# A change to a kernel

A Trainium2 kernel in raw Bass. Each change is traced through the code before it is run; then its result is given, and at the end why.

## The inputs

From the reference program:

~~~python
D_MODEL = 1024
BATCH = 1
SEQ = 1024
DEPTH = 2
DEC_BATCH = 8
DEC_SEQ = 4
PAST_LEN = 1024
PAGE_SIZE = 128
N_SELF = DEPTH // 2
MLSTM_HEADS = 8
MLSTM_DK = D_MODEL // 16
MLSTM_DV = D_MODEL // 8
MLSTM_CHUNK = 128
SB_HEADS = 16
SB_HEAD_DIM = D_MODEL // SB_HEADS
SB_BLOCK = 128
SB_BIAS_INIT = -6.0
D_FF = 4 * D_MODEL
EPS = 1e-6
kernel_name = 'yoco_mlstm_stickbreak_step'
_drawn_inputs = setup_inputs
def setup_inputs(seed: int = 0) -> dict:
    key = jax.random.key(seed)
    ks = jax.random.split(key, 24)
    f32 = jnp.float32
    n_pages = PAST_LEN // PAGE_SIZE
    n_used = DEC_BATCH * n_pages
    n_phys = n_used + (n_used + 3) // 4
    n_cross = DEPTH - N_SELF
    in_a = 2 * MLSTM_HEADS * MLSTM_DK + 2 * MLSTM_HEADS * MLSTM_DV + 2 * MLSTM_HEADS
    sbw = SB_HEADS * SB_HEAD_DIM
    def nrm(k, shape, scale=1.0):
        return jax.random.normal(k, shape, f32) * scale
    def gain(k, shape):
        return 1.0 + 0.02 * jax.random.normal(k, shape, f32)
    page_table = jax.random.permutation(ks[7], n_phys)[:n_used].reshape(DEC_BATCH, n_pages).astype(jnp.int32)
    return {
        'x_prompt': nrm(ks[0], (BATCH, SEQ, D_MODEL)),
        'x_sample': nrm(ks[1], (DEC_BATCH, DEC_SEQ, D_MODEL)),
        'state_c': nrm(ks[2], (N_SELF, DEC_BATCH, MLSTM_HEADS, MLSTM_DK, MLSTM_DV), 0.1),
        'state_n': nrm(ks[3], (N_SELF, DEC_BATCH, MLSTM_HEADS, MLSTM_DK), 0.1),
        'state_m': nrm(ks[4], (N_SELF, DEC_BATCH, MLSTM_HEADS)),
        'cache_k': nrm(ks[5], (n_phys, PAGE_SIZE, SB_HEADS, SB_HEAD_DIM)),
        'cache_v': nrm(ks[6], (n_phys, PAGE_SIZE, SB_HEADS, SB_HEAD_DIM)),
        'page_table': page_table,
        'norm_mix': gain(ks[8], (DEPTH, D_MODEL)),
        'norm_mlp': gain(ks[9], (DEPTH, D_MODEL)),
        'w_in_a': nrm(ks[10], (N_SELF, D_MODEL, in_a), D_MODEL ** -0.5),
        'b_i': nrm(ks[11], (N_SELF, MLSTM_HEADS), 0.1),
        'b_f': 3.0 + 3.0 * jax.random.uniform(ks[12], (N_SELF, MLSTM_HEADS), f32),
        'head_norm_a': gain(ks[13], (N_SELF, MLSTM_HEADS, MLSTM_DV)),
        'w_out_a': nrm(ks[14], (N_SELF, MLSTM_HEADS * MLSTM_DV, D_MODEL), (MLSTM_HEADS * MLSTM_DV) ** -0.5),
        'norm_kv': gain(ks[15], (D_MODEL,)),
        'w_kv': nrm(ks[16], (D_MODEL, 2 * sbw), D_MODEL ** -0.5),
        'w_q_b': nrm(ks[17], (n_cross, D_MODEL, sbw), D_MODEL ** -0.5),
        'w_out_b': nrm(ks[18], (n_cross, sbw, D_MODEL), sbw ** -0.5),
        'sb_bias': SB_BIAS_INIT + 0.5 * jax.random.normal(ks[22], (n_cross, SB_HEADS), f32),
        'w_up': nrm(ks[19], (DEPTH, D_MODEL, D_FF), D_MODEL ** -0.5),
        'w_down': nrm(ks[20], (DEPTH, D_FF, D_MODEL), D_FF ** -0.5),
        'norm_final': gain(ks[21], (D_MODEL,)),
    }
def setup_inputs(seed=0):
    import zlib
    import numpy as np
    out = dict(_drawn_inputs(seed))
    spreads = {}
    factors = {'head_norm_a': 5.031,
     'norm_kv': 8.189,
     'norm_final': 7.521,
     'cache_k': 3.092,
     'norm_mlp': 3.968}
    for name, (base, spread) in spreads.items():
        noise = np.random.default_rng([zlib.crc32(name.encode()), seed]).standard_normal(out[name].shape)
        drawn = base * np.exp(spread * noise) if base else spread * noise
        out[name] = __import__('jax').numpy.asarray(drawn.astype(out[name].dtype))
    for name, factor in factors.items():
        out[name] = (out[name] * factor).astype(out[name].dtype)
    return out
~~~

## The kernel

This version passes the check below. Parts that the changes do not touch are left out, as marked.

~~~python
from contextlib import ExitStack
import concourse.bass as bass
from concourse import mybir
ALU = mybir.AluOpType
ACT = mybir.ActivationFunctionType
AX = mybir.AxisListType
F32 = mybir.dt.float32
F32R = mybir.dt.float32r
BF16 = mybir.dt.bfloat16
I32 = mybir.dt.int32
P = 128
D = 1024
# ... lines 13 to 25 left out
PAGE, NPG = 128, 8
# ... lines 27 to 44 left out
class Pipe:
# ... lines 46 to 53 left out
    def leave(self, trips):
        assert self.n - self.start == self.per, (self.n - self.start, self.per)
# ... lines 56 to 62 left out
def weight_turns(eng, stages, panel):
    n = tiles = before = 0
    for turns, panels in stages:
        per, per_tiles = len(panels), sum(x[1] for x in panels)
        assert per % 2 == 0 or (turns == 1 and panels is stages[-1][1])
# ... lines 68 to 74 left out
        before = panels[-1][1]
        if turns > 1:
            with eng.Fori(1, turns) as i:
                turn(i, before)
        n, tiles = n + per * turns, tiles + per_tiles * turns
# ... lines 80 to 106 left out
    def panel(i, n, in_slot, slot, tiles, src, gain=None):
# ... lines 108 to 116 left out
    for slot, (ap, _) in enumerate(head.panels):
# ... lines 118 to 121 left out
    for slot, (_, gain) in enumerate(head.panels):
# ... lines 123 to 136 left out
def dense_panel(pe, m, w, n, slot, before, x_ready=None):
# ... lines 138 to 143 left out
def dense_first(pe, m, w, n, slot, before, x, between=None, at=KT // 2, bank0=0):
# ... lines 145 to 148 left out
    for k in range(KT):
        if k == at and between is not None:
# ... lines 151 to 994 left out
                if x == 0 and p:
                    dve.wait_ge(num_in, 3 * p)
                    dve.wait_ge(state_out, 64 * p)
                for i, cb in enumerate(range(*TRIO_P[x])):
                    add = m.bank[7][:, i * DA:(i + 1) * DA]
                    if cb == 0:
                        dve.tensor_copy(C[:, 1, :], add).then_inc(c_ready, 1)
                    else:
                        dve.wait_ge(c_ready, NC * p + cb)
                        dve.scalar_tensor_tensor(out=C[:, cb + 1, :], in0=C[:, cb, :], scalar=decb[:, p, cb:cb + 1],
                                                 in1=add, op0=ALU.mult, op1=ALU.add).then_inc(c_ready, 1)
            def add_states_sample(p, x):
                dve.wait_ge(dcs_ready, 3 * p + x + 1)
                if x == 0:
                    dve.wait_ge(num_in, 3 * p + 3)
                for i, b in enumerate(range(*TRIO_S[x])):
                    last = dve.scalar_tensor_tensor(out=Cs[p % 2][:, b, :], in0=Cs[p % 2][:, b, :], scalar=decb[:, p, NC + b:NC + b + 1],
                                                    in1=m.bank[2][:, i * DA:(i + 1) * DA], op0=ALU.mult, op1=ALU.add)
                last.then_inc(cs_ready, 1)
            def sums(p):
                dve.wait_ge(num_out, 3 * p + 3)
                step(dve.scalar_tensor_tensor(out=den[:, :, :], in0=num[:, :, :, DV], scalar=-1.0, in1=num[:, :, :, DV],
                                              op0=ALU.mult, op1=ALU.max))
                step(dve.tensor_tensor(den[:, :, :], den[:, :, :], tokg[:, :, 64 + 2 * p:64 + 2 * p + 2].rearrange("p c h -> p h c"), ALU.max))
                step(dve.reciprocal(den[:, :, :], den[:, :, :]))
                step(dve.tensor_tensor(den2[:, :, :], den[:, :, :], den[:, :, :], ALU.mult))
                for h2 in range(2):
                    dve.wait_ge(sq_ready, 4 * p + 2 * h2 + 2)
                    dve.tensor_reduce(ss[:, h2, 0:NC], m.sq[h2][:, 0:SEQ].rearrange("p (c e) -> p c e", e=DV), AX.X, ALU.add)
                    step(dve.tensor_reduce(ss[0:NS, h2, NC:NB], sqs[:, h2:h2 + 1, :], AX.X, ALU.add))
                dve.tensor_tensor(ss[:, :, :], ss[:, :, :], den2[:, :, :], ALU.mult).then_inc(ss_ready, 1)
            def scale_heads(p):
                dve.wait_ge(r_ready, 2 * p + 2)
                step(dve.tensor_tensor(den[:, :, :], den[:, :, :], ss[:, :, :], ALU.mult))
                for h2 in range(2):
                    hv = num[:, h2, :, 0:DV]
                    dve.tensor_tensor(hv, hv, den[:, h2, :].unsqueeze(2).broadcast_to([P, NB, DV]), ALU.mult).then_inc(hn_ready, 1)
            def gate_out(x):
                _, p, (h2, g) = x
                b0, nb = GROUPS[g]
                dve.wait_ge(turned, TURN_NO[x] + 1)
                dve.wait_ge(o_ready, 2 * p + h2 + 1)
                t0, n = (b0 * P, nb * P) if b0 < NC else (SEQ, NS)
                gate = m.h[:, 2 * p + h2, t0:t0 + n]
                dve.scalar_tensor_tensor(out=gate, in0=m.bank[5 + TURN_NO[x] % 2][:, 0:n], scalar=ghead[:, 2 * p + h2:2 * p + h2 + 1],
                                         in1=gate, op0=ALU.mult, op1=ALU.mult).then_inc(turn_read_dve, 1)
            for p in range(HP + 1):
                if p:
                    sums(p - 1)
                if p == HP:
                    scale_heads(p - 1)
                for i, (x, fill) in enumerate(PLANS[p]):
                    if x[0] == "wsp":
                        weigh_queries(p, x[2])
                    elif x[0] == "scores":
                        if x[2] == 0:
                            weigh_keys(p)
                        weigh_scores(p, x[2])
                    elif x[0] == "dc":
                        add_states(p, x[2])
                    elif x[0] == "dcs":
                        add_states_sample(p, x[2])
                    elif x[0] == "out":
                        gate_out(x)
                    for t, part in fill:
                        if part == len(THIRDS) - 1:
                            read_out(tau_of(p, t))
                    if i == 4 and 0 < p < HP:
                        scale_heads(p - 1)
def mixer_b(nc, m, own):
    PAIRS = HB // 2
    GROUPS = [(0, 4), (4, 4), (8, 1)]
    SLOTS, RING = NC, 8
    PB, PAGES = 8, 2
    HALF = NPG // 2
    TILE_AT = [7, 6, 5, 4, 3, 2, 1, 0]
    CHUNKS = [[(512, (t + 1) * P), (0, 512)] if t >= 4 else [(0, (t + 1) * P)] for t in TILE_AT]
    CHUNK0 = [sum(len(x) for x in CHUNKS[:n]) for n in range(SLOTS + 1)]
    PACKS = [[(c, min(2, t + 1 - 2 * c)) for c in range(t // 2, -1, -1)] for t in TILE_AT]
    PACK0 = [sum(len(x) for x in PACKS[:n]) for n in range(SLOTS + 1)]
# ... lines 1075 to 1081 stand in the diff
    TILES = 3 * NT
    assert sum(THIRDS_AT) == TILES * len(THIRDS)
    EARLY, LAST = -2, SLOTS * PAIRS + 1
    def at(table, s, default=None):
        out = []
        for back in (-1, 0, 1):
            p, n = s // SLOTS - back, s % SLOTS + back * SLOTS
            if 0 <= p < PAIRS and n in table:
                out.append((p, table[n]))
        return out
    def turns_of(s):
        p, n = divmod(s, SLOTS)
        rows = [(kind, q, y) for q, kind in at(ROWS_AT, s) for y in range(3)]
        rows += [("new", q, g) for q, g in at(NEW_AT, s)]
        pages = [("page", p, (g, half, j)) for p, (g, half) in at(KEYS_AT, s) for j in range(SG)]
        last = s - PACK_AFTER
        packs = []
        if 0 <= last < SLOTS * PAIRS:
            p, n = divmod(last, SLOTS)
            packs = [("pack", p, (n, c)) for c in range(len(PACKS[n]))]
        sat = [("sat", p, (g, x)) for p, g in at(SAT_AT, s) for x in range(3)]
        out = []
        for i in range(max(len(pages), len(packs))):
            out += pages[i:i + 1] + packs[i:i + 1]
        return rows + out + sat + [("ys", p, g) for p, g in at(YS_AT, s)]
    TURNS = [x for s in range(EARLY, LAST) for x in turns_of(s)]
    TURN_NO = {x: i for i, x in enumerate(TURNS)}
    with ExitStack() as c:
        sb = own.tensor
        q, k = [sb(f"q{i}", [P, T]) for i in range(2)], [sb(f"k{i}", [P, T]) for i in range(2)]
        vst = sb("v_next", [P, T])
        krow, vrow = sb("k_rows", [P, NB, P]), [sb(f"v_rows{i}", [P, NB, P]) for i in range(2)]
        a = [sb(f"weights{i}", [P, 512]) for i in range(RING)]
        aT = [sb(f"weights_t{i}", [P, 512]) for i in range(2)]
        sticks = [m.sq[i] for i in range(2)]
        a_s, omb_s = sb("weights_sample", [P, T]), m.acc
        asT = sb("weights_sample_t", [P, NB, P])
        pages = [sb(f"pages{i}", [P, PAGES, P]) for i in range(PB)]
        kpT = [sb(f"page_keys_t{i}", [P, 512]) for i in range(SG)]
        qd = sb("q_sample", [P, SB, ROWS])
        ys = sb("y_sample_rows", [P, P])
        bias, nbias = sb("bias", [P, HB]), sb("minus_bias", [P, HB])
        sbias, nsbias = sb("bias_sample", [P, PAIRS]), sb("minus_bias_sample", [P, PAIRS])
        w, s = m.heads[2].w, m.heads[2].s
        spilled = m.heads[2].spilled
        landed, filled, chain = own.sem("b_landed"), own.sem("fills"), own.sem("dve_step")
        turned, turn_read = own.sem("turned"), own.sem("turn_read")
        stored_v, stored_k = own.sem("v_rows_stored"), own.sem("k_rows_stored")
        z_ready, gates_ready, scanned, a_ready = own.sem("z_ready"), own.sem("gates_ready"), own.sem("scanned"), own.sem("weights_ready")
        pv_ready, y_ok = own.sem("pv_ready"), own.sem("y_tile")
        page_in, v_used = [own.sem(f"pages_in{i}") for i in range(PB)], own.sem("value_pages_used")
        qd_ready, zs_done, gates_s = own.sem("q_sample_ready"), own.sem("zs_by_seq"), own.sem("gates_s_ready")
        scanned_s, as_ready = own.sem("scanned_s"), own.sem("weights_s_ready")
        pvs_done, ys_read, ys_ok = own.sem("pvs_by_seq"), own.sem("ys_rows_ready"), own.sem("ys_tile")
        wq_v = m.d["w_q_b"][0].rearrange("(k p) (m j) -> m p k j", p=P, j=P)
        wkv_v = m.d["w_kv"].rearrange("(k p) (m j) -> m p k j", p=P, j=P)
        panels = []
        for pp in range(PAIRS):
            panels += [(lambda i, pp=pp: wq_v[pp], NT, m.g_mix[1]),
                       (lambda i, pp=pp: wkv_v[pp], NT, m.g_kv),
                       (lambda i, pp=pp: wkv_v[pp + 8], NT, m.g_kv)]
        kp_d, vp_d = (x[0].rearrange("(c p) (q h) e -> q p c (h e)", p=P, h=2) for x in (m.d["k_prompt"], m.d["v_prompt"]))
        ks_d, vs_d = (x.rearrange("b t (q h) e -> q (b t) (h e)", h=2) for x in (m.d["k_sample"], m.d["v_sample"]))
        ck_d, cv_d = (x.rearrange("(b g) s (q h) e -> q b s g (h e)", b=2 * SB, h=2) for x in (m.k_pages, m.v_pages))
        block = c.enter_context(nc.Block())
        def hr(h2):
            return slice(h2 * DH, (h2 + 1) * DH)
        def quad(j):
            return slice(j * ROWS, (j + 1) * ROWS)
        QUARTERS = NPG // PAGES
        LOADS = 2 * SB * QUARTERS
        def load_of(l):
            p, x = divmod(l, LOADS)
            g, x = divmod(x, LOADS // 2)
            kind, x = divmod(x, LOADS // 4)
            if kind == 0:
                half, x = divmod(x, 2 * SG)
                j, part = divmod(x, 2)
                return p, "keys", g, 2 * half + part, j
            quarter, j = divmod(x, SG)
            return p, "values", g, quarter, j
# ... lines 1163 to 1173 left out
        def _(eng):
# ... lines 1175 to 1186 left out
            def load_page(l):
                p, kind, g, quarter, j = load_of(l)
                if l >= PB:
# ... lines 1190 to 1192 left out
                    else:
                        eng.wait_ge(v_used, (pu * 2 + gu) * QUARTERS + qu + 1)
# ... lines 1195 to 1202 left out
            for slot in range(EARLY, LAST):
                for p, n in at(WEIGHTS_AT, slot):
                    if 3 * p + n < len(panels):
                        weights(3 * p + n)
                used = len(at(KEYS_AT, slot)) * 2 * SG + len(at(VALUES_AT, slot)) * SG * QUARTERS
# ... lines 1208 to 1211 left out
                for p, kind in at(STORES_AT, slot):
                    rows, prompt, sample, stored = (vrow[p % 2], vp_d, vs_d, stored_v) if kind == "values" else (krow, kp_d, ks_d, stored_k)
# ... lines 1214 to 1233 left out
        def _(pe):
# ... lines 1235 to 1265 left out
            def turn(x):
# ... lines 1267 to 1271 left out
                if kind in ("values", "keys"):
                    b0, nb = GROUPS[e]
                    if kind == "values" and e == 0:
                        pe.wait_ge(w.tile_free[0], (p + 1) * TILES)
                    src = vst if kind == "values" else k[p % 2]
# ... lines 1277 to 1285 left out
                            col = (part * PAGES + i) * P
                            last = pe.transpose(bank[:, col:col + P], pages[l % PB][:, i, :], m.ident[:, :])
                elif kind == "new":
                    pe.wait_ge(w.tile_free[0], p * TILES + 2 * NT)
                    pe.wait_ge(qd_ready, p * 2 + 2)
                    for j in range(SG):
                        pe.matmul(bank[quad(j), 0:NS], qd[:, SG * e + j, :], k[p % 2][:, SEQ:T], start=True, stop=False,
                                  skip_group_check=True)
                    last = pe.matmul(bank[:, 0:NS], m.identb[:, :], m.new_mask[:, e, :], start=False, stop=True,
                                     skip_group_check=True)
                elif kind == "pack":
                    n, y = e
                    c, blocks = PACKS[n][y]
                    if y == 0 or c == 1:
                        pe.wait_ge(a_ready, unit_no(p, n, 1 if len(CHUNKS[n]) > 1 and c < 2 else 0, 1) + 1)
                    for i in range(blocks):
                        for h2 in range(2):
                            col = (2 * i + h2) * P
                            last = pe.transpose(bank[:, col:col + P], a_block(p, n, 2 * c + i, h2), m.ident[:, :])
                elif kind == "sat":
                    g, part = e
                    if part == 0:
                        pe.wait_ge(as_ready, 2 * (p * 2 + g + 1))
                    if part < 2:
                        for i in range(4):
                            last = pe.transpose(bank[:, i * P:(i + 1) * P], a_s[:, (4 * part + i) * P:(4 * part + i + 1) * P],
                                                m.ident[:, :])
                    else:
                        last = pe.transpose(bank[0:NS, 0:P], a_s[:, SEQ:T], m.ident[:, :])
                else:
                    pe.wait_ge(ys_read, p * 2 + e + 1)
                    last = pe.transpose(bank[:, 0:P], ys[:, :], m.ident[:, :])
                last.then_inc(turned, 1)
            def follow(y):
                kind, p, e = y
                if kind == "page" and e[2] == SG - 1:
                    g, half, _ = e
                    pe.wait_ge(turn_read, TURN_NO[y] + 1)
                    if half == 0:
                        pe.wait_ge(qd_ready, p * 2 + 2)
                        pe.wait_ge(w.tile_free[0], NT)
                        if p or g:
                            pe.wait_ge(ys_read, p * 2 + g)
                    else:
                        pe.wait_ge(gates_s, p * 4 + g * 2 + 1)
                    for j in range(SG):
                        last = pe.matmul(m.bank[2][quad(j), :], qd[:, SG * g + j, :], kpT[j][:, :], start=True, stop=True,
                                         skip_group_check=True)
                    last.then_inc(zs_done, 1)
                elif kind == "pack":
                    n, x = e
                    c, blocks = PACKS[n][x]
                    no = p * PACK0[SLOTS] + PACK0[n] + x
                    pe.wait_ge(turn_read, TURN_NO[y] + 1)
                    if x == 0 and (p or n):
                        pe.wait_ge(y_ok, p * SLOTS + n)
                    for i in range(blocks):
                        kb = 2 * c + i
                        for h2 in range(2):
                            col = (2 * i + h2) * P
                            last = pe.matmul(m.bank[7][hr(h2), 0:P], vrow[p % 2][:, kb, hr(h2)], aT[no % 2][:, col:col + P],
                                             start=(x == 0 and i == 0), stop=(c == 0 and i == blocks - 1), skip_group_check=True)
                    last.then_inc(pv_ready, 1)
            def values(p, g, quarter):
                if quarter == 0:
                    pe.wait_ge(turn_read, TURN_NO["sat", p, (g, 2)] + 1)
                    pe.wait_ge(gates_s, p * 4 + g * 2 + 2)
                for j in range(SG):
                    l = load_no(p, "values", g, quarter, j)
                    pe.wait_ge(page_in[l % PB], 16 * (l // PB + 1))
                for i in range(PAGES):
                    for j in range(SG):
                        l = load_no(p, "values", g, quarter, j)
                        last = pe.matmul(m.bank[2][quad(j), 0:P], asT[:, quarter * PAGES + i, quad(j)], pages[l % PB][:, i, :],
                                         start=(quarter == 0 and i == 0), stop=False, skip_group_check=True)
                last.then_inc(v_used, 1)
                if quarter == QUARTERS - 1:
                    for j in range(SG):
                        last = pe.matmul(m.bank[2][quad(j), 0:P], asT[0:NS, NC, quad(j)], vrow[p % 2][0:NS, NC, :], start=False,
                                         stop=True, skip_group_check=True)
# ... lines 1366 to 1372 stand in the diff
                    z(p, n, 0)
                before = None
                for i, y in enumerate(turns_of(slot)):
                    turn(y)
                    if fill:
                        third(p, d)
                        d, fill = d + 1, fill - 1
                    if i == 1 and lower:
                        z(p, n, 1)
                    if before is not None:
                        follow(before)
                    before = y
# ... lines 1385 to 1390 stand in the diff
                if before is not None:
# ... lines 1392 to 1397 stand in the diff
            for e in range(NT, TILES):
                pe.wait_ge(w.split, e // NT + 1)
                if e >= NT + 2:
                    pe.wait_ge(w.tile_free[0], e - 1)
                slot = (e // NT) % 2
                dense_tile(pe, m.whi[slot], m.wlo[slot], KT, 0, m.xhi, m.xlo, e % NT, m.bank[e % 2])\
                    .then_inc(w.tile_ready, 1)
                if e == 2 * NT - 1:
                    turns(EARLY, 0, 0)
            turns(EARLY + 1, 0, 0)
            for slot in range(LAST):
                p, n = divmod(slot, SLOTS)
                turns(slot, THIRDS_AT[n] if p < PAIRS - 1 else 0, sum(THIRDS_AT[:n]))
        @block.scalar
        def _(act):
            def gates(p, n, x, h2):
                c0, c1 = CHUNKS[n][x]
                act.wait_ge(z_ready, p * CHUNK0[SLOTS] + CHUNK0[n] + x + 1)
                u, head = unit_no(p, n, x, h2), 2 * p + h2
                if u >= RING:
                    pu, nu, xu, _ = UNITS[u - RING]
                    upper = len(CHUNKS[nu]) > 1 and xu == 0
                    act.wait_ge(turned, TURN_NO["pack", pu, (nu, len(PACKS[nu]) - (3 if upper else 1))] + 1)
                if x == 0 and u >= 2:
                    act.wait_ge(a_ready, u - 1)
                zb, skip = m.bank[3 + h2], int(c0 == 0)
                act.activation(a[u % RING][:, 0:c1 - c0], zb[:, 0:c1 - c0], ACT.Sigmoid, bias=bias[:, head:head + 1])
                act.activation(sticks[h2][:, c0 + skip - 1:c1 - 1], zb[:, skip:c1 - c0], ACT.Sigmoid,
                               bias=nbias[:, head:head + 1], scale=-1.0).then_inc(gates_ready, 1)
            def gates_sample(p, g, x):
                act.wait_ge(zs_done, p * 4 + g * 2 + x + 1)
                cols = slice(512 * (1 - x), 512 * (1 - x) + 512)
                act.activation(a_s[:, cols], m.bank[2][:, :], ACT.Sigmoid, bias=sbias[:, p:p + 1])
                act.activation(omb_s[:, cols], m.bank[2][:, :], ACT.Sigmoid, bias=nsbias[:, p:p + 1], scale=-1.0).then_inc(gates_s, 1)
            def read_turn(y):
                kind, p, e = y
                act.wait_ge(turned, TURN_NO[y] + 1)
                bank = m.bank[5 + TURN_NO[y] % 2]
                if kind in ("values", "keys"):
                    b0, nb = GROUPS[e]
                    n = P if e < 2 else NS
                    if kind == "values":
                        if e == 0 and p >= 2:
                            act.wait_ge(pv_ready, (p - 1) * PACK0[SLOTS])
                            act.wait_ge(pvs_done, (p - 1) * 2)
                            act.wait_ge(stored_v, 32 * (p - 1))
                        dst = vrow[p % 2]
                    else:
                        if e == 0 and p:
                            act.wait_ge(stored_k, 32 * p)
                        dst = krow
                    src = bank[0:n, :].rearrange("p (j e) -> p j e", e=P)[:, 0:nb, :]
                    act.copy(dst[0:n, b0:b0 + nb, :], src).then_inc(turn_read, 1)
                elif kind == "page":
                    g, half, j = e
                    if j == 0 and (p or g or half):
                        act.wait_ge(zs_done, p * 4 + g * 2 + half)
                    act.copy(kpT[j][:, :], bank[:, :]).then_inc(turn_read, 1)
                elif kind == "new":
                    if p or e:
                        pu, gu = (p, 0) if e else (p - 1, 1)
                        act.wait_ge(turned, TURN_NO["sat", pu, (gu, 2)] + 1)
                        act.wait_ge(as_ready, 2 * (p * 2 + e))
                    act.activation(a_s[:, SEQ:T], bank[:, 0:NS], ACT.Sigmoid, bias=sbias[:, p:p + 1])
                    act.activation(omb_s[:, SEQ:T], bank[:, 0:NS], ACT.Sigmoid, bias=nsbias[:, p:p + 1], scale=-1.0)\
                        .then_inc(turn_read, 1)
                elif kind == "pack":
                    n, c = e
                    no, width = p * PACK0[SLOTS] + PACK0[n] + c, PACKS[n][c][1] * 2 * P
                    if no >= 2:
                        act.wait_ge(pv_ready, no - 1)
                    act.copy(aT[no % 2][:, 0:width], bank[:, 0:width]).then_inc(turn_read, 1)
                elif kind == "sat":
                    g, part = e
                    if part == 0 and (p or g):
                        act.wait_ge(pvs_done, p * 2 + g)
                    if part < 2:
                        act.copy(asT[:, 4 * part:4 * part + 4, :], bank[:, :].rearrange("p (j e) -> p j e", e=P))\
                            .then_inc(turn_read, 1)
                    else:
                        act.copy(asT[0:NS, NC, :], bank[0:NS, 0:P]).then_inc(turn_read, 1)
                else:
                    for h2 in range(2):
                        dst = m.h[hr(h2), p, SEQ + SG * ST * e:SEQ + SG * ST * (e + 1)].rearrange("p (j t) -> p j t", t=ST)
                        src = bank[hr(h2), 0:P].rearrange("p (j r) -> p j r", j=SG)[:, :, 0:2 * ST]
                        ins = act.copy(dst, src.rearrange("p j (t h) -> p j t h", h=2)[:, :, :, h2])
                    ins.then_inc(turn_read, 1)
            def rows_sample(p, g):
                act.wait_ge(pvs_done, p * 2 + g + 1)
                if p or g:
                    pu, gu = (p, 0) if g else (p - 1, 1)
                    act.wait_ge(turned, TURN_NO["ys", pu, gu] + 1)
                act.copy(ys[:, :], m.bank[2][:, 0:P]).then_inc(ys_read, 1)
            for slot in range(EARLY, LAST):
                p, n = divmod(slot, SLOTS)
                turns = turns_of(slot)
                tiles = 0 <= p < PAIRS
                lower = tiles and len(CHUNKS[n]) > 1
                due = [(x, h2) for x in range(len(CHUNKS[n])) for h2 in range(2)] if tiles else []
                if due:
                    gates(p, n, *due.pop(0))
                for i, y in enumerate(turns):
# ... lines 1500 to 1505 stand in the diff
                    act.wait_ge(landed, 48)
                    act.wait_ge(chain, 2)
                if turns and turns[-1][0] == "page" and turns[-1][2][2] == SG - 1:
# ... lines 1509 to 1516 stand in the diff
            dve.wait_ge(s.rs, 1)
            def read_out(tau, bank):
                p, e = divmod(tau, TILES)
                j, t = divmod(e, NT)
                ts = slice(t * TW, (t + 1) * TW)
                dve.wait_ge(w.tile_ready, tau + 1)
                if j == 0:
                    ins = dve.scalar_tensor_tensor(out=q[p % 2][:, ts], in0=bank[:, 0:TW], scalar=DH ** -0.5,
                                                   in1=m.rs[:, ts], op0=ALU.mult, op1=ALU.mult)
                else:
                    if j == 2 and t == 0 and p:
                        dve.wait_ge(turned, TURN_NO["values", p - 1, 2] + 1)
                    ins = dve.tensor_tensor(k[p % 2][:, ts] if j == 1 else vst[:, ts], bank[:, 0:TW], m.rs[:, ts], ALU.mult)
                ins.then_inc(w.tile_free[0], 1)
            def sample_queries(p):
                dve.wait_ge(w.tile_free[0], p * TILES + NT)
                if p:
                    dve.wait_ge(zs_done, p * 4)
                    dve.wait_ge(turned, TURN_NO["new", p - 1, 1] + 1)
                for h2 in range(2):
                    dst = qd[hr(h2), :, 0:2 * ST].rearrange("p b (t h) -> p b t h", h=2)[:, :, :, h2]
                    dve.tensor_copy(dst, q[p % 2][hr(h2), SEQ:T].rearrange("p (b t) -> p b t", t=ST)).then_inc(qd_ready, 1)
            def chain_of(p, n, x):
                c0, c1 = CHUNKS[n][x]
                u = unit_no(p, n, x, 0)
                lo, hi = max(c0 - 1, 0), c1 - 1
                for h2 in range(2):
                    stick = sticks[h2][:, lo:hi][:, ::-1]
                    dve.wait_ge(gates_ready, u + h2 + 1)
                    dve.tensor_tensor_scan(stick, stick, m.zero[:, 0:1].broadcast_to([P, hi - lo]),
                                           sticks[h2][:, hi:hi + 1] if x else 1.0, ALU.mult, ALU.add).then_inc(scanned, 1)
                top = c1 if x else c1 - 1
                for h2 in range(2):
                    dve.wait_ge(scanned, u + h2 + 1)
                    at_ = a[(u + h2) % RING][:, 0:top - c0]
                    dve.tensor_tensor(at_, at_, sticks[h2][:, c0:top], ALU.mult).then_inc(a_ready, 1)
            def chain_sample(p, g, part):
                c0, c1 = ((512, T), (0, 512))[part]
                one_less = omb_s[:, c0:c1][:, ::-1]
                dve.wait_ge(gates_s, p * 4 + g * 2 + part + 1)
                if part == 0:
                    dve.wait_ge(turn_read, TURN_NO["new", p, g] + 1)
                dve.tensor_tensor_scan(one_less, one_less, m.zero[:, 0:1].broadcast_to([P, c1 - c0]),
                                       omb_s[:, c1:c1 + 1] if part else 1.0, ALU.mult, ALU.add).then_inc(scanned_s, 1)
                dve.wait_ge(scanned_s, 2 * (p * 2 + g) + part + 1)
                top = c1 if part else T - 1
                dve.tensor_tensor(a_s[:, c0:top], a_s[:, c0:top], omb_s[:, c0 + 1:top + 1], ALU.mult).then_inc(as_ready, 1)
            def run_out(p, n):
                tile = TILE_AT[n]
                dve.wait_ge(pv_ready, p * PACK0[SLOTS] + PACK0[n + 1])
                dve.tensor_copy(m.h[:, p, tile * P:(tile + 1) * P], m.bank[7][:, 0:P]).then_inc(y_ok, 1)
            for tau in range(TILES):
                read_out(tau, m.bank[5 + tau if tau < NT else tau % 2])
                if tau == NT - 1:
                    dve.wait_ge(filled, 1)
                    sample_queries(0)
                if tau == NT + 1:
                    dve.wait_ge(landed, 48)
                    dve.tensor_scalar(nbias[:, :], bias[:, :], -1.0, None, ALU.mult).then_inc(chain, 1)
                    dve.tensor_scalar(nsbias[:, :], sbias[:, :], -1.0, None, ALU.mult).then_inc(chain, 1)
            chain_sample(0, 0, 0)
            for slot in range(LAST + 1):
                p, n = divmod(slot, SLOTS)
                last = slot - PACK_AFTER - 1
                if 0 <= last < SLOTS * PAIRS:
                    run_out(*divmod(last, SLOTS))
                for pc, g in at(SUMS_AT, slot):
                    chain_sample(pc, g, 1)
                done = []
                if p < PAIRS - 1:
                    d = sum(THIRDS_AT[:n])
                    done = [(p + 1) * TILES + x // len(THIRDS) for x in range(d, d + THIRDS_AT[n]) if x % len(THIRDS) == len(THIRDS) - 1]
                if p < PAIRS:
                    chain_of(p, n, 0)
                for tau in done[0:1]:
                    read_out(tau, m.bank[tau % 2])
                if p < PAIRS and len(CHUNKS[n]) > 1:
                    chain_of(p, n, 1)
                for tau in done[1:]:
                    read_out(tau, m.bank[tau % 2])
                for pc, g in at(LATER_AT, slot):
                    chain_sample(pc, g, 0)
                for pq, _ in at(QUERIES_AT, slot):
                    if pq:
                        sample_queries(pq)
def out_and_mlp(nc, m, own, w_out, w_up, w_down, gain, gather, head, after, norm_after):
    with ExitStack() as c:
# ... lines 1604 to 1646 left out
        def _(pe):
# ... lines 1648 to 1683 left out
            if norm_after:
# ... lines 1685 to 1688 left out
                dense_first(pe, m, after.w, 0, 0, 0, after.s.x, between=sums, at=KT - 2, bank0=5)
# ... lines 1690 to 1862 left out
~~~

## The check

Each version is built for the chip and then run in the instruction-level simulator with its race detector on. The run must end, and the outputs must be finite and agree with the reference within bounds. A version can fail by a data race, a semaphore race, a deadlock, NaN or inf, wrong values, a read of memory that it has not written, or a refusal by the build. The simulator fills memory that was never written with NaN and refuses most reads of bytes that still belong to an earlier tile.

## Change 1, to the kernel above

~~~diff
--- before.py
+++ after.py
@@ -1075,7 +1075,8 @@
     PACK_AFTER, ROWS_AT = 1, {0: "values", 5: "keys"}
     KEYS_AT, NEW_AT = {-2: (0, 0), -1: (0, 1), 2: (1, 0), 3: (1, 1)}, {-2: 0, 2: 1}
     QUERIES_AT, LATER_AT, SUMS_AT, SAT_AT, VALUES_AT, YS_AT = {-3: 0}, {-1: 0, 3: 1}, {0: 0, 4: 1}, {0: 0, 4: 1}, {1: 0, 5: 1}, {2: 0, 6: 1}
-    VALUES_AFTER = {0: [0], 1: [1], 3: [2]}
+    VALUES_AFTER = {0: [0, 1], 3: [2]}
+    LAST_VALUES_AT, LAST_AFTER = {2: 0, 6: 1}, 1
     WEIGHTS_AT, STORES_AT = {0: 4, 1: 5, 4: 6}, {2: "values", 6: "keys"}
     THIRDS_AT = [4, 2, 2, 2, 4, 4, 4, 5]
     THIRDS = [(0, 3), (3, 6), (6, 8)]
@@ -1366,7 +1367,7 @@
                     last.then_inc(pvs_done, 1)
             def turns(slot, fill, d):
                 p, n = divmod(slot, SLOTS)
-                quarters = [(q, g, x) for q, g in at(VALUES_AT, slot) for x in range(QUARTERS)]
+                quarters = [(q, g, x) for q, g in at(VALUES_AT, slot) for x in range(QUARTERS - 1)]
                 tiles = 0 <= p < PAIRS
                 lower = tiles and len(CHUNKS[n]) > 1
                 if tiles:
@@ -1385,6 +1386,9 @@
                     for x in VALUES_AFTER.get(i, ()):
                         if x < len(quarters):
                             values(*quarters[x])
+                    if i == LAST_AFTER:
+                        for q, g in at(LAST_VALUES_AT, slot):
+                            values(q, g, QUARTERS - 1)
                 while fill:
                     third(p, d)
                     d, fill = d + 1, fill - 1
@@ -1392,6 +1396,7 @@
                     follow(before)
                 if len(turns_of(slot)) < 2 and lower:
                     z(p, n, 1)
+                assert len(turns_of(slot)) > LAST_AFTER or not at(LAST_VALUES_AT, slot)
                 placed = sum(len(x) for i, x in VALUES_AFTER.items() if i < len(turns_of(slot)))
                 for y in quarters[placed:]:
                     values(*y)
@@ -1500,6 +1505,9 @@
                     read_turn(y)
                     if due and (due[0][0] == 0 or i):
                         gates(p, n, *due.pop(0))
+                    if i == LAST_AFTER + 1:
+                        for q, g in at(LAST_VALUES_AT, slot):
+                            rows_sample(q, g)
                     if i and turns[i - 1][0] == "page" and turns[i - 1][2][2] == SG - 1:
                         gates_sample(turns[i - 1][1], *turns[i - 1][2][:2])
                 if slot == EARLY:
@@ -1509,8 +1517,6 @@
                     gates_sample(turns[-1][1], *turns[-1][2][:2])
                 for x, h2 in due:
                     gates(p, n, x, h2)
-                for q, g in at(VALUES_AT, slot):
-                    rows_sample(q, g)
         @block.vector
         def _(dve):
             dve.wait_ge(spilled, 16 * KT)
~~~

### Trace

1. The hunks in the diff's order.
- Hunk 1: `VALUES_AFTER` becomes `{0: [0, 1], 3: [2]}`. `LAST_VALUES_AT = {2: 0, 6: 1}` and `LAST_AFTER = 1` are new.
- Hunk 2 (PE): `quarters` covers `range(QUARTERS - 1)`, so quarters 0 to 2 only. This touches bank 2, `asT`, `pages` and `v_used`.
- Hunk 3 (PE): after turn index 1, quarter 3 runs for the entry of `LAST_VALUES_AT`. This touches bank 2, `vrow`, `v_used` and `pvs_done`.
- Hunk 4 (PE): a build assert on the number of turns.
- Hunk 5 (ACT): `rows_sample` after the read of turn index 2. This touches bank 2, `ys`, `pvs_done` and `ys_read`.
- Hunk 6 (ACT): the old `rows_sample` at the end of the `VALUES_AT` slots is removed.

2. Constants. `PAIRS = HB // 2`, with 16 heads, is 8. `SLOTS = NC` is 8 blocks of 128 tokens. `QUARTERS = NPG // PAGES` = 4. `LAST = SLOTS * PAIRS + 1` = 65. `SG` is in left-out lines, but 512-column banks split into `quad(j)` and `LOADS = 2 * SB * QUARTERS` = 64 with SB = 8 fit SG = 4.

3. Hunks 1 and 2: are quarters 0 to 2 all issued, once each? In slot 1 of a pair, `VALUES_AT` gives group 0, so `quarters` has three entries. After turn 0 come quarters 0 and 1, after turn 3 comes quarter 2. `placed` sums 2 + 1 = 3 when more than three turns exist, and `quarters[3:]` is empty. With fewer turns, `placed` = 2 and the tail issues quarter 2. Slot 57 has the four packs of tile 7. Slot 61 has three key rows plus two packs of tile 3. Each quarter appears once.

4. Page ring of 8. Does the delay of quarter 3 starve a load that comes before it? For pair 0, values of group 0 are loads 16 to 31, and quarter 3 is loads 28 to 31. Those reuse the buffers of loads 20 to 23, which quarter 1 releases. Turn 1 of slot 2 is a key page with loads 32 and 33, which need buffers from loads 24 and 25, released by quarter 2 in slot 1. Quarter 3 then frees buffers for loads 36 to 39, first used by the page j = 2 at turn 5. The printed waits `v_used, (pu * 2 + gu) * QUARTERS + qu + 1` remain consistent, because the quarters still run in order. How far ahead the loads are issued relative to weights and stores is in left-out lines.

5. Bank 2 in slot 2 of a pair. `turns_of` there gives new, page 0, pack, page 1, pack, page 2, pack, page 3, pack, ys: ten turns, as tile 6 has four packs. PE does turn 0; then turn 1, `follow` of turn 0, and quarter 3 with `last.then_inc(pvs_done, 1)`. ACT reads turns 0, 1 and 2, then waits in `rows_sample` on `act.wait_ge(pvs_done, p * 2 + g + 1)`. The next bank 2 writer is `follow` of page 3, for j = `SG - 1`, at i = 8. Its `pe.wait_ge(ys_read, p * 2 + g)` with g = 1 asks for 2p + 1, which is exactly this `rows_sample`. The copy out is thus ordered before the new scores.

6. `asT` and `a_s`. Could the next "sat" read overwrite `asT` before quarter 3 has used it? The next "sat" is in slot 4, and its copy does `act.wait_ge(pvs_done, p * 2 + g)`. Quarter 3 increments that on its final matmuls, so the copy follows them. `vrow[p % 2]` is refilled only from pair p + 2, behind `act.wait_ge(pvs_done, (p - 1) * 2)` written for that later p; it covers both groups of the pair two back.

7. Slot 6 of a middle pair, p = 3, slot 30. `NEW_AT` and `KEYS_AT` at -2 match through `back = -1`, giving pair 4: one "new" and four pages. Packs are those of n = 5, `TILE_AT[5]` = 2, so c = 1, 0: two packs. The list is new, page, pack, page, pack, page, page, ys, with ys at index 7. ACT runs `rows_sample(3, 1)` after index 2, well before it reads ys. PE waits at ys on `ys_read, p * 2 + e + 1` = 8, and that has a producer ahead. This slot proceeds.

8. Slot 6 of the last pair: p = 7, slot 62. What is left when pair 8 does not exist? `at` keeps only `0 <= p < PAIRS`, so the -2 entries drop out: no "new" and no pages. `ROWS_AT` has keys 0 and 5, `SAT_AT` has 0 and 4, so neither contributes. Packs: `last = 62 - 1 = 61`, n = 5, two packs. `YS_AT` at 6 adds ("ys", 7, 1). The list is pack 0, pack 1, ys: length 3, with ys at index 2. The assert of hunk 4 asks `3 > LAST_AFTER` = 1 and passes, so the build does not stop there on this count.

9. PE in slot 62. At i = 0: `turn(pack 0)`. At i = 1: `turn(pack 1)`, `follow(pack 0)`, `values(7, 1, 3)`, which brings `pvs_done` to 16. At i = 2: `turn(ys)`, which executes `pe.wait_ge(ys_read, p * 2 + e + 1)` = 16 before its transpose and `last.then_inc(turned, 1)`. Only `rows_sample` increments `ys_read`, once per (p, g), so 16 needs `rows_sample(7, 1)`.

10. ACT in slot 62. At i = 0 and 1 it reads the packs. At i = 2 the loop body begins with `read_turn(y)` for y = ys, which does `act.wait_ge(turned, TURN_NO[y] + 1)`. The call `rows_sample(q, g)` under `if i == LAST_AFTER + 1` stands after `read_turn(y)` in the same iteration. So ACT waits for the ys transpose, and that transpose waits for an increment later in ACT's own stream.

11. Can another increment release either wait? `turned` counts one per turn in PE order, and ys is number `TURN_NO` + 1, so later turns cannot fill it because PE is blocked. `ys_read` stands at 15, from groups 0 and 1 of pairs 0 to 6 and group 0 of pair 7. Each engine works through its own stream, so neither passes its wait. Before the change, `rows_sample(7, 1)` ran at the end of slot 61, so no such cycle existed.

12. Slot 58 for comparison: `NEW_AT` and `KEYS_AT` at 2 match pair 7 itself, so it has ten turns and proceeds. The cycle is specific to slot 62 and independent of timing.

13. Ranking. Steps 3 to 7 show no earlier fault in the printed lines. Steps 8 to 11 show a certain circular wait in slot 62, between PE on `ys_read` >= 16 and ACT on `turned`. The forecast is a deadlock.

Verdict before the run: it deadlocks (chance of passing: 3 in 100).

### Result

The version deadlocked.

~~~text
DeadlockException: Deadlock detected!
simulate(): machine quiescent with 44 timeline(s) still parked — deadlock:
  core 0 I-17354: parked on SemWait { wait: SyncWait { sync_type: semaphore, id: 200, ant_name: Some("p4_ys_rows_ready"), wait_mode: sem_ge_imm, wait_value: Some(16), wait_reg: None }, receive_overhead_ns: 29 }
  core 0 I-19520: parked on SemWait { wait: SyncWait { sync_type: semaphore, id: 175, ant_name: Some("p4_turned"), wait_mode: sem_ge_imm, wait_value: Some(414), wait_reg: None }, receive_overhead_ns: 8 }
[cut]
~~~

## Trying a fix

Steps 9 to 11 found it: `p4_ys_rows_ready` parked at 16 is PE's `ys_read` wait in slot 62; `p4_turned` parked at 414 is ACT's wait for ("ys", 7, 1), turn 413. The list is cut. `rows_sample` must precede that turn's read, hence index `LAST_AFTER`.

~~~diff
--- before.py
+++ after.py
@@ -1506,5 +1506,5 @@
                     if due and (due[0][0] == 0 or i):
                         gates(p, n, *due.pop(0))
-                    if i == LAST_AFTER + 1:
+                    if i == LAST_AFTER:
                         for q, g in at(LAST_VALUES_AT, slot):
                             rows_sample(q, g)
~~~

ACT now copies bank 2 after reading pack 1 and before waiting for ys. PE issues quarter 3 before turning ys, so both waits have earlier producers. The assert guarantees that index 1 exists. The new risk is ACT waiting for `pvs_done` before reading turn 2, but PE needs only turn 0's read to reach quarter 3, and `z(p, n, 1)` precedes it. A hidden page-loader or end-of-kernel fault remains possible, though the failed run already reached slot 62. Chance of passing: 93 in 100.

The patched version passed the check.

The pass confirms that the circular wait is gone; the patched version was not run on a chip. It cures the fault and keeps quarter 3 at its new place. It gives up reading turn 2 before `rows_sample`, in the long slots too. "PE needs only turn 0's read" is too narrow: in slot 62 `follow` of pack 0 also does `pe.wait_ge(y_ok, p * SLOTS + n)`, which DVE supplies. Some of the waits that PE meets before quarter 3, in `turn`, `z` and `third`, stand in left-out lines, so the printed code alone does not settle that ACT's earlier wait for `pvs_done` is safe in every slot; the pass covers it.

## Why change 1 failed

The deciding rule comes from the code: two in-order instruction streams each wait on an increment that stands later in the other. Before the change, `rows_sample(7, 1)` stood at the end of slot 61 in ACT's stream, ahead of every turn read of slot 62. A chip would hang too, since each engine runs its own stream and synchronizes only through semaphores; not run there.

The trace in hindsight. The forecast was right. Steps 8 to 11 decided it: the short turn list of slot 62, then the circular wait. The trace left the count for `turned` symbolic, and the message supplied it. Step 2 partly inferred SG = 4 because its definition is left out, and step 4 left the order of page loads to left-out lines. The pass of the patched version shows that neither caused a failure in the simulator. The trace named no second fault, and the run showed none.

To carry over. When a call that signals one engine is moved to a fixed index in a list of turns, write out the shortest list, here the last pair's, and check that the call still comes before the engine's own wait on the turn that needs the signal.
